# A change to a kernel

A Trainium2 kernel in Tile for eight cores. Each change is traced through the code before it is run; then its result is given, and at the end why.

## The inputs

From the reference program:

~~~python
D_MODEL = 1024
BATCH = 1
SEQ = 512
DEPTH = 2
GRID_W = 64
CTX_LEN = 256
D_MIX = D_MODEL
CONV_W = D_MIX // 4
CONV_GROUPS = 4
CONV_K = 31
GLA_W = D_MIX // 4
GLA_HEADS = 4
GLA_DV = GLA_W // GLA_HEADS
GLA_DK = GLA_DV // 2
GLA_RANK = 16
GLA_GATE_NORM = 16.0
GLA_CHUNK = 64
ATT_W = D_MIX - CONV_W - GLA_W
HEAD_DIM = 64
N_HEADS = ATT_W // HEAD_DIM
N_KV_HEADS = 2
Q_BLOCK = 128
ROPE_BASE = 10000.0
ROT_FREQS = HEAD_DIM // 4
D_FF = 2816
N_MOD = 9
EPS = 1e-6
IN_SIZES = (CONV_W, CONV_W, GLA_HEADS * GLA_DK, GLA_HEADS * GLA_DK, GLA_W, GLA_W,
            GLA_RANK, GLA_RANK, ATT_W, N_KV_HEADS * HEAD_DIM, N_KV_HEADS * HEAD_DIM)
IN_WIDTH = sum(IN_SIZES)
kernel_name = "hymba_style_conv_gla_gqa_macaron_dit"
_drawn_inputs = setup_float32
def setup_float32(seed: int = 0) -> dict:
    key = jax.random.key(0)
    ks = jax.random.split(key, 20)
    nrm = lambda k, shape, s: jax.random.normal(k, shape, jnp.float32) * s
    D = D_MODEL
    return {
        "x": nrm(ks[0], (BATCH, SEQ, D), 1.0),
        "c": nrm(ks[1], (BATCH, D), 1.0),
        "ctx": nrm(ks[2], (BATCH, CTX_LEN, D), 1.0),
        "c_ctx": nrm(ks[3], (D,), 1.0),
        "w_ada": nrm(ks[4], (DEPTH, D, N_MOD * D), 0.5 * D ** -0.5),
        "b_ada": nrm(ks[5], (DEPTH, N_MOD * D), 0.02),
        "g_norm": 1.0 + nrm(ks[6], (DEPTH, 3, D), 0.02),
        "w_ffn_in": nrm(ks[7], (DEPTH, 2, D, 2 * D_FF), D ** -0.5),
        "w_ffn_out": nrm(ks[8], (DEPTH, 2, D_FF, D), D_FF ** -0.5),
        "w_in": nrm(ks[9], (DEPTH, D, IN_WIDTH), D ** -0.5),
        "w_out": nrm(ks[10], (DEPTH, D_MIX, D), D_MIX ** -0.5),
        "w_dw": nrm(ks[11], (DEPTH, CONV_K, CONV_W), CONV_K ** -0.5),
        "b_dw": nrm(ks[12], (DEPTH, CONV_W), 0.02),
        "conv_norm_g": 1.0 + nrm(ks[13], (DEPTH, CONV_W), 0.02),
        "conv_norm_b": nrm(ks[14], (DEPTH, CONV_W), 0.02),
        "w_gla_gate": nrm(ks[15], (DEPTH, 2, GLA_RANK, GLA_HEADS * GLA_DK), GLA_RANK ** -0.5),
        "b_gla_gate": nrm(ks[16], (DEPTH, 2, GLA_HEADS * GLA_DK), 0.1),
        "gla_norm_g": 1.0 + nrm(ks[17], (DEPTH, GLA_HEADS, GLA_DV), 0.02),
        "q_norm_g": 1.0 + nrm(ks[18], (DEPTH, HEAD_DIM), 0.02),
        "k_norm_g": 1.0 + nrm(ks[19], (DEPTH, HEAD_DIM), 0.02),
    }
def setup_float32(seed=0):
    import zlib
    import numpy as np
    out = dict(_drawn_inputs(seed))
    spreads = {}
    factors = {'ctx': 2.811,
     'g_norm': 6.318,
     'b_dw': 43.465,
     'conv_norm_g': 64.0,
     'conv_norm_b': 64.0,
     'b_gla_gate': 8.0,
     'gla_norm_g': 8.0,
     'q_norm_g': 8.0,
     'k_norm_g': 8.0}
    for name, (base, spread) in spreads.items():
        noise = np.random.default_rng([zlib.crc32(name.encode()), seed]).standard_normal(out[name].shape)
        drawn = base * np.exp(spread * noise) if base else spread * noise
        out[name] = __import__('jax').numpy.asarray(drawn.astype(out[name].dtype))
    for name, factor in factors.items():
        out[name] = (out[name] * factor).astype(out[name].dtype)
    return out
def setup_inputs():
    return {k: jnp.asarray(v).astype(jnp.bfloat16) for k, v in setup_float32(0).items()}
~~~

## The kernel

This version passes the check below. Parts that the changes do not touch are left out, as marked.

~~~python
import math
import ml_dtypes
import numpy as np
import concourse.bass as bass
from concourse import mybir
BF = mybir.dt.bfloat16
HF = mybir.dt.float16
F32 = mybir.dt.float32
U8 = mybir.dt.uint8
AL = mybir.AluOpType
AF = mybir.ActivationFunctionType
X = mybir.AxisListType.X
G = [list(range(8))]
EPS = 1e-6
C3 = ("core_a", "core_b", "hbm")
MB = ((0, 128), (128, 128), (256, 96))
def input_shard_spec():
    return {
        "x": (None, None, C3),
        "ctx": (None, None, C3),
        "g_norm": (None, None, C3),
        "w_ffn_out": (None, None, C3, None),
        "w_out": (None, None, C3),
        "w_dw": (None, None, C3),
        "b_dw": (None, C3),
        "conv_norm_g": (None, C3),
        "conv_norm_b": (None, C3),
    }
def _consts():
    c = {}
    eye = np.eye(128, dtype=np.float32)
    rot = np.zeros((128, 128), np.float32)
    for hd in range(2):
        for ax in range(2):
# ... lines 35 to 44 left out
    sin = np.repeat(np.sin(ang)[:, :, None, :], 2, axis=2).reshape(512, 64).T
    cos = np.concatenate([cos, cos], 0)
    sin = np.concatenate([sin, sin], 0)
    c["h"] = np.concatenate([eye, rot, cos, sin], 1).astype(np.float16)
    sel2 = np.zeros((128, 2), np.float32)
    sel2[:64, 0] = 1
    sel2[64:, 1] = 1
    bo4 = np.zeros((128, 4), np.float32)
    for q in range(4):
        bo4[32 * q : 32 * q + 32, q] = 1
    id32 = np.tile(np.eye(32, dtype=np.float32), (4, 1))
    rep = np.zeros((128, 128), np.float32)
    rep[:32] = id32.T
    c["f"] = np.concatenate([eye, sel2, bo4, np.ones((128, 2), np.float32), id32, rep, np.kron(np.eye(2), np.ones((64, 64)))], 1).astype(ml_dtypes.bfloat16)
    selc = np.zeros((8, 128, 8), np.float32)
    for p in range(8):
        for r in range(8):
            if r // 2 == p // 2:
                selc[p, :, r] = 1
    c["selc"] = selc
    j = np.arange(128)[:, None]
    i = np.arange(128)[None, :]
    same = (j // 64) == (i // 64)
    m = np.stack([same & (j <= i), same & (j >= i)], 1)
    c["mask"] = m.astype(np.uint8)
    return c
class Sched:
    def __init__(self):
        self.t = 0.0
        self.dve = 0.0
        self.evt = {}
        self.gens = []
        self.n = 0
    def signal(self, key, lat=0.0):
        self.evt[key] = max(self.t, self.dve if lat < 0 else 0) + abs(lat)
    def spawn(self, gen, prio=1, delay=0.0):
        self.n += 1
        self.gens.append([prio, self.n, self.t + delay, None, gen])
    def ready(self, g):
        if g[3] is None:
            return g[2]
        return max(g[2], self.evt[g[3]]) if g[3] in self.evt else None
    def run(self, rec):
        while self.gens:
            cand = [(self.ready(g), g) for g in self.gens]
            cand = [(r, g) for r, g in cand if r is not None]
            assert cand, [g[3] for g in self.gens]
            now = [g for r, g in cand if r <= self.t]
            if not now:
                self.t = min(r for r, g in cand)
                continue
            g = min(now, key=lambda g: (g[0], g[1]))
            loc = g[4].gi_frame.f_locals if g[4].gi_frame else {}
            name = g[4].gi_code.co_name
            if name == "stream" or len(g) < 6:
                g[5:] = [name + "_".join(str(loc[v]) for v in ("c", "i", "j", "k", "n", "key", "js") if v in loc)]
            rec.label = g[5]
            try:
                r = next(g[4])
            except StopIteration:
                self.gens.remove(g)
                continue
            if isinstance(r, str):
                g[3] = r
                g[2] = self.t
                continue
            pe, dve, lat = r
            g[3] = None
            self.t += pe
            end = self.t
            if dve:
                self.dve = max(self.dve, self.t) + dve
                end = self.dve
            g[2] = end + lat
OFF = {
    "": -518, "stream0": -290, "stream2": 1, "stream0_0_0": 579, "stream1_0_0": -257, "stream2_0_0": -17,
    "ada_gen0_['mod00']_(0, 1)": 209, "ffn0_0_0": 82, "zeros": -701, "act_blockact0000": 299,
    "act_blockact0001": -660, "act_blockact0002": 1188, "ffn1_0_0": 212, "ada_gen0_['gate00']_(2,)": 57,
    "act_blockact1000": -578, "ffn_out0_0_0": -1782, "ada_gen0_['mod01']_(3, 4)": -533, "y_out": 148,
    "act_blockact1001": -451, "act_blockact1002": 1210, "ffn2_0_0": 544, "ffn_res0_0_0": -37,
    "act_blockact2000": 2894, "ffn_out1_0_0": 170, "prep": -239, "stream0_0_1": -13,
    "ada_gen0_['gate01']_(5,)": 642, "act_blockact2001": -2170, "act_blockact2002": -1664, "ffn_out2_0_0": -57,
    "ffn_res1_0_0": 1809, "stream1_0_1": -280, "win0_0": -696, "ffn_res2_0_0": -255, "vgate0_0": -37,
    "qkrope0_0": 270, "glu0_0": 1399, "stream2_0_1": -57, "conv0_256": 276, "win1_0": 1270,
    "ada_gen0_['mod02']_(6, 7)": 243, "ada_gen0_['gate02', 'ada0done']_(8,)": -200, "gla0_256": 182,
    "vgate1_0": 1563, "qkrope1_0": 372, "glu1_0": -454, "att0_0": 265, "win2_0": 370, "vgate2_0": 1978,
    "qkrope2_0": -63, "glu2_0": -1028, "conv0_512": 1600, "ada_gen1_['mod10']_(0, 1)": -435, "wout0_0": 352,
    "att1_0": 233, "att2_0": 2140, "gla0_512": 1689, "stream0_0_2": 24, "ffn0_0_1": 4841, "wout1_0": -574,
    "act_blockact0010": -101, "wout2_0": 25, "act_blockact0011": 4278, "act_blockact0012": 130, "stream1_0_2": 3,
    "stream2_0_2": 137, "ffn_out0_0_1": 395, "ada_gen1_['gate10']_(2,)": -428, "ada_gen1_['mod11']_(3, 4)": 297,
    "ffn1_0_1": 273, "ffn_res0_0_1": 164, "act_blockact1010": -793, "stream0_1_0": -1874,
    "act_blockact1011": -279, "act_blockact1012": 772, "ffn2_0_1": 3124, "ada_gen1_['gate11']_(5,)": -915,
    "ada_gen1_['mod12']_(6, 7)": -54, "ada_gen1_['gate12']_(8,)": -257, "act_blockact2010": 1276,
    "ffn_out1_0_1": 637, "act_blockact2011": 282, "act_blockact2012": -375, "ffn0_1_0": 137, "ffn_res1_0_1": 171,
    "act_blockact0100": 707, "ffn_out2_0_1": -774, "stream1_1_0": -811, "act_blockact0101": 27,
    "act_blockact0102": -308, "ffn_out0_1_0": -68, "ffn_res2_0_1": 1704, "stream2_1_0": 1232, "ffn1_1_0": 1490,
    "ffn_res0_1_0": -16, "act_blockact1100": -125, "act_blockact1101": -613, "act_blockact1102": 185,
    "stream0_1_1": -281, "ffn2_1_0": -6, "ffn_out1_1_0": -83, "act_blockact2100": -1301, "act_blockact2101": 834,
    "act_blockact2102": -769, "win0_1": 113, "ffn_res1_1_0": -16, "vgate0_1": -75, "qkrope0_1": -338,
    "stream1_1_1": -671, "ffn_out2_1_0": 590, "ffn_res2_1_0": 63, "win1_1": 284, "stream2_1_1": -3582,
    "vgate1_1": -1640, "qkrope1_1": 13, "glu1_1": -1441, "win2_1": -802, "vgate2_1": -1400, "qkrope2_1": -255,
    "glu2_1": 4, "conv1_512": -929, "att1_1": -1698, "att2_1": 2998, "gla1_512": -71, "wout1_1": 67,
    "wout2_1": 1283, "stream1_1_2": 449, "stream2_1_2": -369, "ffn1_1_1": -181, "act_blockact1110": -154,
    "act_blockact1111": 32, "act_blockact1112": 458, "ffn2_1_1": -82, "act_blockact2110": -498,
    "ffn_out1_1_1": -230, "act_blockact2111": 1599, "act_blockact2112": 79, "ffn_out2_1_1": 155,
    "ffn_res1_1_1": -26, "ffn_res2_1_1": -72,
}
class Rec:
    LN = 1280
    def __init__(self, nc, P):
        self.nc = nc
        self.ops = []
        self.acc = {}
        self.masks = {}
        self.tag = {}
        self.fixed = {}
    def region(self, ap):
        key = (ap.tensor.name, ap.offset, tuple(map(tuple, ap.ap)))
        if key in self.masks:
            return self.masks[key]
        row = self.rows[ap.tensor.name]
        p0, f0 = divmod(ap.offset, row)
        f0 = int(f0)
        dims = list(ap.ap)
        np_ = dims[0][1]
        m = 1
        for st, n in reversed(dims[1:]):
            if st == 0 or n == 1:
                continue
            if st < 0:
                f0 += st * (n - 1)
                st = -st
            if st == 1 and m == 1:
                m = (1 << n) - 1
                continue
            r = 0
            for k in range(n):
                r |= m << (k * st)
            m = r
        out = (ap.tensor.name, p0, p0 + np_, m << f0)
        self.masks[key] = out
        return out
    rows = {}
    def add(self, eng, fn, outs, ins, dur, lat, kind=None, fixed=None, dma=0.0):
        i = len(self.ops)
        o = dict(label=self.label, i=i, eng=eng, fn=fn, dur=dur, lat=lat, kind=kind, preds={}, succs=[], fixed=fixed, dma=dma)
        o["w"] = [self.region(a) for a in outs]
        o["r"] = [self.region(a) for a in ins]
        for isw, regs in ((False, o["r"]), (True, o["w"])):
            for t, p0, p1, m in regs:
                for j, jw, q0, q1, m2 in self.acc.get(t, ()):
                    if j == i or not (isw or jw):
                        continue
                    if t not in self.psum and (q1 <= p0 or p1 <= q0 or not (m & m2)):
                        continue
                    raw = jw and not isw
                    o["preds"][j] = o["preds"].get(j, False) or raw or (isw and jw)
        for t, p0, p1, m in o["r"]:
            self.acc.setdefault(t, []).append((i, False, p0, p1, m))
        for t, p0, p1, m in o["w"]:
            lst = self.acc.setdefault(t, [])
            if t in self.psum:
                lst[:] = [a for a in lst if not a[1] or a[0] == i]
                lst[:] = [a for a in lst if a[1]]
            lst[:] = [a for a in lst if not (a[2] >= p0 and a[3] <= p1 and (a[4] & ~m) == 0 and a[0] != i)]
            lst.append((i, True, p0, p1, m))
        self.ops.append(o)
        return o
    psum = set()
    label = ""
    def run(self, S, PO, SP, prio=None):
        ops = self.ops
        for o in ops:
            for j in o["preds"]:
                ops[j]["succs"].append(o["i"])
        self.release = {}
        for _ in range(self.passes):
            order, start, fin = self.plan(prio)
            self.release = {
                o["i"]: min((start[k] for k in o["succs"]), default=0.0) - self.ahead
                for o in ops if o["kind"] == "ld" and o["fixed"] is None
            }
        order, start, fin = self.plan(prio)
        self.issue(order, S, PO, SP)
    def plan(self, prio):
# ... lines 230 to 232 left out
        for o in reversed(ops):
            cp[o["i"]] = o["dur"] + o["lat"] + max((cp[k] for k in o["succs"]), default=0.0)
        tiles = {}
        for o in ops:
# ... lines 237 to 257 left out
        def pe_time(o, s_, commit=False):
            k = int((s_ + self.phase) // 3413.3)
            w = cols.get(k - 1, 0) >= 2975
            w2 = w and cols.get(k - 2, 0) >= 2975
            d = max(o["cols"] * (0.513 if w2 else 0.4167 if w else 0.8333), 26 if o["cols"] < 64 else 0)
            if s_ > free["PE"] + 5:
                d += o["mrows"] * (0.4167 if w else 0.8333)
            if commit:
                cols[k] = cols.get(k, 0) + o["cols"] * o["krows"] / 128
            return d
# ... lines 268 to 275 left out
        def ready(o):
            r = 0.0
            for j, hard in o["preds"].items():
                p = ops[j]
                if p["eng"] == o["eng"] and p["eng"] in ("PE",):
                    r = max(r, start[j])
                elif p["eng"] == o["eng"]:
                    r = max(r, fin[j] - p["lat"] + 120 if p["kind"] not in ("x", "ld") else fin[j])
                elif hard:
                    r = max(r, fin[j])
                else:
                    r = max(r, fin[j] - (p["lat"] if p["kind"] not in ("x", "ld") else 0) + 100)
            return r
        banks = [[t for t in {r[0] for r in o["w"] + o["r"]} if t in self.psum] for o in ops]
# ... lines 290 to 295 left out
        while avail:
# ... lines 297 to 300 left out
            for i in avail:
                o = ops[i]
                e = o["eng"]
                if e == "PE" and glue is not None and i != glue:
                    continue
                s_ = max(r0[i], free[e])
                ok = True
                for t in news[i]:
                    if t not in held:
                        tag = self.tag[t][0]
                        f = slots[tag]
                        if not f or nxt[tag] != gen[t]:
                            ok = False
                            break
                        s_ = max(s_, min(f))
                if not ok:
                    continue
                if e in ("DVE", "ACT"):
                    for t in banks[i]:
                        if t in port and port[t][0] != e:
                            s_ = max(s_, port[t][1] + 130)
                if o["kind"] == "ld" and o["fixed"] is None:
                    s_ = max(s_, dma - 1200, self.dma1, self.release.get(i, 0.0))
                elif o["kind"] in ("A", "B") and o["kind"] != table:
                    s_ += self.LN
# ... lines 326 to 329 left out
            assert bye, "no slot"
            best = min(bye.values())
            best = (best[0], best[1], best[2])
            s_, _, i = best
# ... lines 334 to 336 left out
            for t in {w[0] for w in o["w"]}:
                if t in self.tag and t not in held:
                    f = slots[self.tag[t][0]]
                    f.remove(min(f))
                    nxt[self.tag[t][0]] += 1
                    held[t] = 0.0
# ... lines 343 to 363 left out
            if o["kind"] == "x":
                free[e] = s_ + 60
                d0 = max(dma, s_ + 330)
                dma = d0 + o["dma"]
                fin[i] = dma + 480
            elif o["kind"] == "ld":
                if o["fixed"] is not None:
                    fin[i] = o["fixed"]
                else:
                    if gate is not None:
                        free["POOL"] = max(free["POOL"], s_) + 190
                    free[e] = s_ + 380
                    d0 = max(dma, s_ + 1200)
                    dma = d0 + o["dma"]
                    fin[i] = dma + 1000 + o["margin"]
# ... lines 379 to 384 left out
            for t in {r[0] for r in o["w"] + o["r"]}:
                left[t] -= 1
                if t in self.tag:
                    held[t] = max(held[t], fin[i] + 50)
                    if left[t] == 0:
                        slots[self.tag[t][0]].append(held[t])
# ... lines 391 to 395 left out
        assert sum(not isinstance(k, tuple) for k in order) == n
        self.makespan = max(fin)
        self.order = order
        self.start, self.fin = start, fin
        return order, start, fin
    def issue(self, order, S, PO, SP):
        ops = self.ops
        for k in order:
            if isinstance(k, tuple):
                if k[0] == "tab":
                    S.preload_act_table_set("silu_and_others" if k[1] == "A" else "natural_log_exp_and_others")
                elif k[2] is not None:
                    dst, src = ops[k[1]]["ldst"], ops[k[2]]["src"]
                    PO.tensor_scalar(out=first(dst), in0=first(src), scalar1=0.0, scalar2=None, op0=AL.mult)
            else:
                ops[k]["fn"]()
# ... lines 412 to 417 left out
def first(ap):
    while len(ap.shape) > 2:
        ap = ap[:, 0]
    return ap[0:1, 0:1]
class Eng:
    def __init__(self, rec, real, name):
        self.rec, self.real, self.name = rec, real, name
    def __getattr__(self, method):
        real, rec, name = self.real, self.rec, self.name
        def call(*a, **k):
# ... lines 428 to 440 left out
            if method == "matmul":
                f32 = a[1].dtype == F32
                dur, lat = max(26, nfree * 0.513) * (4 if f32 else 1), 198
            elif method == "transpose":
                dur, lat = max(26, nfree * 0.513), 198
            elif name == "ACT":
                nf = nfree
                dur, lat = (51 if ps_in else 95) + nf * 0.833, 140
                f = a[2] if len(a) > 2 else k.get("func")
                if method == "activation":
                    kind = "B" if f in (AF.Ln, AF.Exp) else "A" if f in (AF.Tanh, AF.Silu) else None
            elif name == "POOL":
                lat = 150
# ... lines 454 to 492 left out
def kernel(tc, ins, outs):
# ... lines 494 to 496 left out
    V, S, PE, PO = (
        Eng(rec, e, q) for e, q in ((nc.vector, "DVE"), (nc.scalar, "ACT"), (nc.tensor, "PE"), (nc.gpsimd, "POOL"))
    )
    SP = nc.sync
    SPR = Eng(rec, SP, "SP")
# ... lines 502 to 507 left out
    ET = mybir.EngineType
# ... lines 509 to 512 left out
    ):
        def known(t, shape, tag=None, bufs=1, psum=False):
            r = 1
            for q in shape[1:]:
                r *= q
            n = t[:].tensor.name
            rec.rows[n] = r
            if tag:
                rec.tag[n] = (tag, bufs)
            if psum:
                rec.psum.add(n)
            return t
        def pt(shape, dt, name):
            return known(P.tile(shape, dt, name=name, tag=name), shape)
        def wt(shape, dt, name, bufs=2):
            return known(W.tile(shape, dt, name=name, tag=name, bufs=bufs), shape, name, bufs)
        def wl(shape, dt, name, bufs=1):
            return known(P.tile(shape, dt, name=name, tag=name, bufs=bufs), shape, "P" + name, bufs)
        def ps_(shape, dt, name, bufs):
            return known(PS.tile(shape, dt, name=name, tag=name, bufs=bufs), shape, "PS" + name, bufs, True)
        def psf():
            return ps_([128, 2, 256], F32, "ff", 2)
        def psy():
            return ps_([128, 2, 256], F32, "yy", 2)
        def psm(dt=F32):
            return ps_([128, 512 if dt == F32 else 1024], dt, "mm", 4)
# ... lines 539 to 543 left out
        JS = ((0, 1, 2), (3, 4, 5, 6, 7, 8))
        clock = [2000.0]
        margin = [0.0]
        def load(o, s, eng=None, fixed=None, cost=None):
            if cost is None:
# ... lines 549 to 551 left out
                run = o.ap[-1][1] * (1 if o.ap[-1][0] == 1 else 0)
                nb = max(run, 1) * (4 if o.dtype == F32 else 1 if o.dtype == U8 else 2)
                if o.ap[-1][0] != 1:
                    rows *= o.ap[-1][1]
# ... lines 556 to 564 left out
        def go(lst, eng=None, fixed=False):
            for o, s in lst:
                load(o, s, eng, fixed)
        def alloc_ada(i):
            for h in range(2):
                t = wl([128, 8, len(JS[h]), 128], BF, f"wada{h}")
                for q, jj in enumerate(JS[h]):
                    wada[i, jj] = (t, q)
        def load_ada_ap(i, jj):
            t, q = wada[i, jj]
            return (
                t[:, :, q, :],
                ins["w_ada"][i].rearrange("(k p) c -> p k c", p=128)[:, :, bass.ds(pid * 128 + jj * 1024, 128)],
            )
        def load_ada(i, jj):
            go([load_ada_ap(i, jj)])
        SA = nc.scalar
# ... lines 582 to 593 left out
        def load_w1(i, k):
            t = w1[i, k] = wl([128, 8, 704], BF, "w1", 2)
            src = ins["w_ffn_in"][i, k].rearrange("(k p) c -> p k c", p=128)
            return [
                (t[:, :, 352 * u : 352 * u + 352], src[:, :, bass.ds(pid * 352 + 2816 * u, 352)]) for u in range(2)
            ]
        def load_w2(i, k):
            t = w2[i, k] = wl([128, 3, 1024], BF, "w2", 2)
            src = ins["w_ffn_out"][i, k]
            return [
                (t[:, 0:2, :], src[0:256].rearrange("(b p) c -> p b c", p=128)),
                (t[0:96, 2, :], src[256:352]),
            ]
        def load_wi(i):
            t = wi[i] = wl([128, 8, 480], BF, "wi")
            src = ins["w_in"][i].rearrange("(k p) c -> p k c", p=128)
            lst = []
            for o, n, off in (
                (0, 64, kvh * 64 + 1952), (64, 32, pid * 32 + 768), (96, 32, slice(1280, 1312)),
                (128, 64, pid * 64 + 1312), (192, 64, kvh * 64 + 1824), (256, 32, pid * 32 + 256),
                (288, 32, pid * 32 + 1024), (320, 32, pid * 32), (352, 32, head * 32 + 640),
(384, 32, head * 32 + 640), (416, 32, head * 32 + 512), (448, 32, head * 32 + 512),
            ):
                lst.append((t[:, :, o : o + n], src[:, :, off if isinstance(off, slice) else bass.ds(off, n)]))
            return lst
        def load_wo(i):
            t = wo[i] = wl([128, 8, 128], BF, "wo")
            src = ins["w_out"][i]
            return [
                (t[0:32], src[0:256].rearrange("(r p) c -> p r c", p=32)),
                (t[32:64], src[256:512].rearrange("(r p) c -> p r c", p=32)),
                (t[64:128], src[512:1024].rearrange("(r p) c -> p r c", p=64)),
            ]
        LQ = []
        counts = {}
        def done(key, n):
            counts[key] = counts.get(key, 0) + 1
            if counts[key] == n:
                sch.signal(key)
# ... lines 633 to 675 left out
        def small_loads():
# ... lines 677 to 705 left out
            return lst
        def prep():
            V.memset(rmask[:], 1.0)
            V.memset(rmask[:].rearrange("p (n c) -> p n c", c=64)[:, :, 0:1], 0.0)
# ... lines 710 to 727 left out
            V.tensor_copy(prmf[:], pp[:, 0:8])
            sch.signal("prep")
        scf = pt([128, 8, 2], F32, "scf")
        sct = pt([128, 8, 2], F32, "sct")
# ... lines 732 to 736 left out
        def ada_c():
            tp = psm(BF)
            PE.transpose(tp[:, 0:40], prow[:], identb[0:40, 0:40])
            V.tensor_copy(prow_t[:], tp[:, 0:40])
            V.tensor_scalar(
                out=scf[:], in0=prow_t[:, 0:16].rearrange("p (s k) -> p k s", s=2), scalar1=0.5, scalar2=None, op0=AL.mult
            )
            S.activation(sct[:], scf[:], AF.Tanh)
            V.scalar_tensor_tensor(out=scf[:], in0=sct[:], scalar=1.0, in1=scf[:], op0=AL.add, op1=AL.mult)
            V.tensor_copy(sc4[:, :, 0:2], scf[:])
            V.tensor_tensor(out=sc4[:, :, 2:4], in0=scf[:], in1=sc4[:, :, 0:2], op=AL.subtract)
        def ada(i, js):
# ... lines 749 to 753 left out
            m, g, gt = mod[i], gsc[i], gate[i]
            a, b = min(js), max(js) + 1
            pv = pa[:, 0:36].rearrange("p (j c) -> p j c", c=4)
            V.tensor_copy(m[:, a:b], pv[:, a:b, 0:2])
# ... lines 758 to 800 left out
        rsl = {n: pt([32, n], F32, f"rsl{n}") for n in (256, 512)}
        def zeros():
            yield (0, 0, 0)
            PO.memset(kaug[64:65, :], 1.0)
# ... lines 805 to 818 left out
        ):
            sems = list(cc.sems)
            def bcast(dst, src, **kw):
                s = sems.pop()
                def fn():
                    inc = cc.remote_dma_broadcast_einops(dst, src, remote_sem=s, **kw)
                    cc.wait_inc(s, inc, acquire=[dst])
                big = dst.free_size() if callable(getattr(dst, "free_size", None)) else 0
                rec.add("POOL", fn, [dst], [src], 60, 1800 if big > 200 else 500, "x", dma=1456 if big > 200 else 25)
            def hilo_b(src, n, w, rep):
                hl = wt([128, 2, 256], BF, "hlb")
                sb = src.unsqueeze(2).to_broadcast([n, w, rep])
                hv = hl[0:n, :, 0 : w * rep].rearrange("p h (w r) -> p h w r", r=rep)
                V.tensor_copy(hv[:, 0], sb)
                V.tensor_tensor(out=hv[:, 1], in0=sb, in1=hv[:, 0], op=AL.subtract)
                return hl
# ... lines 835 to 870 left out
            def act_block(a, b, mb, ps, key):
                th = wt([128, 256], F32, "th", bufs=3)
                S.activation(th[0:mb], ps[0:mb, 0, :], AF.Silu)
                yield (0, 0, 600)
                V.scalar_tensor_tensor(
                    out=a[0:mb, b, :], in0=th[0:mb], scalar=2.0**-6, in1=ps[0:mb, 1, :], op0=AL.mult, op1=AL.mult
                )
                pop(th)
                yield (0, 800, 100)
                sch.signal(key)
            def y_out(dst, py, s2):
                yield (0, 0, 100)
                S.copy(dst, py)
            def lock():
                lk[0] += 1
                return f"lk{lk[0] - 1}", f"lk{lk[0]}"
# ... lines 887 to 909 left out
            def ffn_out(c, i, k, a, uid):
# ... lines 911 to 914 left out
                for s2 in range(4):
                    py = psy()
                    for s in range(2):
                        o = 128 * (2 * s2 + s)
                        for b, (_, mb) in enumerate(MB):
                            PE.matmul(
                                py[:, s, :], w2[i, k][0:mb, b, o : o + 128], a[0:mb, b, :], start=b == 0, stop=b == 2
                            )
                    sch.spawn(y_out(ys[:, 2 * s2 : 2 * s2 + 2, :], py[:], s2), prio=0, delay=790)
                    yield (790, 0, 0)
                yield (0, 0, 150)
# ... lines 926 to 942 left out
            def vgate(c, i, A, full):
                vT = wt([128, 256], HF, "vT")
                S.copy(vT[:], A[:, 0, :])
                yield (0, 0, 600)
                tp = psm(HF)
# ... lines 948 to 951 left out
                T = slice(2 * c, 2 * c + 2)
                t3 = tp[:, 0:256].rearrange("p (t f) -> p t f", t=2)
                S.copy(vaug[:, T, :], t3[:, :, 0:64])
                S.copy(vgl[:, T, :], t3[:, :, 64:96])
                V.tensor_copy(vtok2[0:64, T, 0, :], t3[0:64, :, 64:96])
                V.tensor_copy(vtok2[64:128, T, 1, :], t3[64:128, :, 64:96])
                za = wt([64, 256], F32, "za")
                la = wt([64, 256], F32, "la")
                S.activation(za[:], pz[0:64, 0:256], AF.Abs, bias=bgf[:, i : i + 1])
                S.activation(za[:], za[:], AF.Exp, scale=-1.0)
                S.activation(la[:], pz[0:64, 0:256], AF.Relu, scale=-1.0, bias=bgf[:, 2 + i : 3 + i])
                S.activation(za[:], za[:], AF.Ln, bias=1.0)
                yield (300, 250, 2200)
                sch.signal(f"v{c}{i}")
# ... lines 966 to 974 left out
                dcs = wt([64, 4], F32, "dcs")
                S.activation(dcs[0:32], c3[0:32, :, 63], AF.Exp, scale=-1.0 / 16)
                S.activation(dcs[32:64], c3[32:64, :, 0], AF.Exp, scale=-1.0 / 16)
                ep = wt([128, 256], F32, "ep")
                em = wt([64, 256], F32, "em")
                S.activation(em[:], cs[:], AF.Exp, scale=1.0 / 16)
                if full:
                    S.activation(ep[64:128], cs[:], AF.Exp, scale=-1.0 / 16, bias=lnq[64:128])
                n0 = 4 * c
                PO.tensor_copy(
# ... lines 985 to 1009 left out
                kt_ = wt([128, 128], BF, "kt")
                S.copy(kt_[:], tp[:, 0:128])
                yield (150, 1000, 300)
                dp = psm()
# ... lines 1014 to 1025 left out
                dv = dp[0:64, 0:128].rearrange("p (n v) -> p v n", v=32)
                S.copy(dsb[0:32, :, n0 : n0 + 4], dv[0:32])
                S.copy(dsb[32:64, :, hi - 3 : hi + 1][:, :, ::-1], dv[32:64])
                if full:
                    for d in range(2):
# ... lines 1031 to 1036 left out
            def qkrope(c, i, A, full):
# ... lines 1038 to 1041 left out
                S.activation(sq[:], A[:, 1, :], AF.Square)
                S.activation(qg[:], A[:, 1, :], AF.Identity, scale=gqk[:, i : i + 1])
                yield (0, 0, 1000)
                ps = psm()
# ... lines 1046 to 1079 left out
            def glu(c, i, B):
                n = 256 if c == 0 else 512
                lo = 0 if c == 0 else 256 * (c - 1)
                sg = wt([32, 256], F32, "sg")
                S.activation(sg[:], B[0:32, 0, :], AF.Tanh, scale=0.5)
                S.activation(rsl[n][:, lo : lo + 256], B[32:64, 0, :], AF.Silu)
                yield (0, 0, 600)
                u0 = 4 + lo // 4
# ... lines 1088 to 1095 left out
            def win(c, i):
# ... lines 1097 to 1099 left out
                A = psf()
                def proj(dst, o, m):
                    for kt in range(8):
                        PE.matmul(dst, wi[i][:, kt, o : o + m], hT[c][:, kt, :], start=kt == 0, stop=kt == 7)
# ... lines 1104 to 1108 left out
                B = psf()
# ... lines 1110 to 1112 left out
                yield (2100 if full else 1050, 0, 0)
                S.copy(gks[c][:], B[:, 1, :])
                sch.signal(f"gk{c}{i}", 500)
                if full:
# ... lines 1117 to 1142 left out
            def att(c, i):
# ... lines 1144 to 1149 left out
                for q in range(2):
                    m2 = wt([128, 2], F32, "m2")
                    for h0 in range(0, nk * 128, 512):
                        w = min(512, nk * 128 - h0)
                        ps = psm()
                        PE.matmul(
                            ps[:, 0:w], qaug[c][0:64, 128 * q : 128 * q + 128], kaug[0:64, h0 : h0 + w], start=True, stop=True
                        )
                        V.tensor_reduce(out=m2[:, h0 // 512 : h0 // 512 + 1], in_=ps[:, 0:w], axis=X, op=AL.max)
                    if nk == 2:
                        V.tensor_scalar(out=mneg[:, q : q + 1], in0=m2[:, 0:1], scalar1=-1.0, scalar2=None, op0=AL.mult)
                    else:
                        V.tensor_scalar(
                            out=mneg[:, q : q + 1], in0=m2[:, 0:1], scalar1=m2[:, 1:2], scalar2=-1.0, op0=AL.max, op1=AL.mult
                        )
                    yield (70 * nk, 150 * nk + 150, 0)
# ... lines 1166 to 1171 left out
                for k in range(nk // 2):
# ... lines 1173 to 1178 left out
                    S.activation(
                        pT[:, 2 * k : 2 * k + 2, :].rearrange("p a b -> p (a b)"), ps[:], AF.Exp
                    )
                    yield (270, 0, 400)
# ... lines 1183 to 1186 left out
                for q in range(2):
                    for k in range(nk):
                        PE.matmul(
                            rb[:, 256 + q : 257 + q], pT[:, k, 128 * q : 128 * q + 128], onesh[:], start=k == 0, stop=k == nk - 1
                        )
                rc = wt([128, 2], F32, "rc")
                V.reciprocal(rc[:], rb[:, 256:258])
                yield (300, 100, 0)
                po = psm()
                for k in range(nk):
                    PE.matmul(po[64:128, 0:256], vaug[:, k, :], pT[:, k, :], start=k == 0, stop=k == nk - 1)
                yield (135 * nk, 0, 0)
                for t in range(2):
                    PE.matmul(
                        rb[64:128, 128 * t : 128 * t + 128], rc[:, t : t + 1].to_broadcast([128, 64]), identf[:],
                        start=True, stop=True,
                    )
                os_ = wt([128, 256], F32, "os")
                S.copy(os_[64:128], po[64:128, 0:256])
                yield (300, 0, 300)
                V.tensor_tensor(out=mixs[n][64:128, lo : lo + 256], in0=os_[64:128], in1=rb[64:128, 0:256], op=AL.mult)
                yield (0, 350, 0)
                sch.signal(f"att{c}{i}")
            def conv(n, i):
                U = n // 4
                mx = mixs[n]
                for c in (0,) if n == 256 else (1, 2):
                    yield f"c{c}{i}"
                yield "prep"
                pc = psm()
                for b in range(9):
                    PE.matmul(pc[:, 0:U], cw[i][:, b, :], hph[n][:, b : b + U], start=b == 0, stop=b == 8)
                yf = wt([128, 128], F32, "yf")
                yb = wt([128, 2, 128], BF, "yb")
                yield (600, 0, 100)
                S.activation(yf[:, 0:U], pc[:, 0:U], AF.Identity, scale=0.5, bias=prmf[:, i : i + 1])
                S.activation(yb[:, 1, 0:U], yf[:, 0:U], AF.Square)
                S.copy(yb[:, 0, 0:U], yf[:, 0:U])
                yield (0, 0, 900)
                ps = psm()
                for g in range(2):
                    PE.matmul(ps[0:U, 4 * g : 4 * g + 4], yb[:, g, 0:U], bo4, start=True, stop=True)
                V.tensor_copy(mst[U][:], ps[0:U, 0:8])
                bcast(mrv[U][:], mst[U][:], repeat="R p t -> S p R t")
                yield (100, 100, 1200)
                sm = wt([128, 8, 8], F32, "sm")
                V.tensor_tensor(
                    out=sm[0:U], in0=mrv[U][:].rearrange("p r t -> p t r"),
                    in1=selc[0:U].unsqueeze(1).to_broadcast([U, 8, 8]), op=AL.mult,
                )
                bc = wt([128, 8], F32, "bc")
                V.tensor_reduce(out=bc[0:U], in_=sm[0:U], axis=X, op=AL.add)
                V.tensor_scalar(out=bc[0:U], in0=bc[0:U], scalar1=1.0 / 64, scalar2=None, op0=AL.mult)
                m2_ = wt([128, 4], F32, "m2_")
                V.tensor_tensor(out=m2_[0:U], in0=bc[0:U, 0:4], in1=bc[0:U, 0:4], op=AL.mult)
                V.tensor_tensor(out=bc[0:U, 4:8], in0=bc[0:U, 4:8], in1=m2_[0:U], op=AL.subtract)
                V.tensor_scalar(out=bc[0:U, 4:8], in0=bc[0:U, 4:8], scalar1=0.0, scalar2=EPS, op0=AL.max, op1=AL.add)
                PO.tensor_tensor(out=bc[0:U, 4:8], in0=bc[0:U, 4:8], in1=mhalf[0:U, 0:4], op=AL.pow)
                yield (0, 800, 1500)
                hl = hilo_b(bc[0:U], U, 8, 32)
                pb = psm()
                for g in range(2):
                    for q in range(2):
                        PE.matmul(
                            pb[:, g * 128 : g * 128 + U], hl[0:U, q, 128 * g : 128 * g + 128], identb[0:U, 0:U],
                            start=q == 0, stop=q == 1,
                        )
                yield (0, 700, 0)
                V.tensor_tensor(out=yf[:, 0:U], in0=yf[:, 0:U], in1=pb[:, 0:U], op=AL.subtract)
                V.tensor_tensor(out=yf[:, 0:U], in0=yf[:, 0:U], in1=pb[:, 128 : 128 + U], op=AL.mult)
                V.tensor_scalar(
                    out=yf[:, 0:U], in0=yf[:, 0:U], scalar1=prmf[:, 2 + i : 3 + i], scalar2=prmf[:, 4 + i : 5 + i],
                    op0=AL.mult, op1=AL.add,
                )
                yield (0, 700, 0)
                for s in range(4):
                    r = slice(32 * s, 32 * s + 32)
                    S.activation(mx[0:32].rearrange("p (u s) -> p s u", s=4)[:, 3 - s], yf[r, 0:U], AF.Silu)
                yield (0, 0, 900)
                sch.signal(f"conv{n}{i}")
            def gla(n, i):
                chunks = (0,) if n == 256 else (1, 2)
                tiles = range(2) if n == 256 else range(2, 6)
                nt = len(tiles)
                mx = mixs[n]
                for c in chunks:
                    yield f"s{c}{i}"
                yield "prep"
                states(0 if n == 256 else 1, i)
                yield (0, 1300, 100)
                pg = psm()
                for T in tiles:
                    o = 128 * (T - tiles[0])
                    for d in range(2):
                        PE.matmul(pg[0:32, o : o + 128], vgl[:, T, :], at[:, T, d, :], start=d == 0, stop=False)
                    for q in range(2):
                        ch = 2 * T + q
                        PE.matmul(
                            pg[0:32, o + 64 * q : o + 64 * q + 64], sst[:, ch, :], qe[:, 64 * ch : 64 * ch + 64],
                            start=False, stop=q == 1,
                        )
                yield (nt * 250, 0, 100)
                o2 = wt([32, 512], BF, "o2", bufs=1)
                S.activation(o2[:, 0:n], pg[0:32, 0:n], AF.Square)
                og = wt([32, 512], F32, "og", bufs=1)
                V.scalar_tensor_tensor(
                    out=og[:, 0:n], in0=pg[0:32, 0:n], scalar=prmf[0:32, 6 + i : 7 + i], in1=rsl[n][:], op0=AL.mult, op1=AL.mult
                )
                yield (0, 600, 0)
                ps = psm()
                for t in range(nt):
                    PE.matmul(ps[:, t : t + 1], o2[:, 128 * t : 128 * t + 128], onesb[0:32], start=True, stop=True)
                V.tensor_copy(gst[nt][:], ps[:, 0:nt])
                bcast(grv[nt][:], gst[nt][:], repeat="R p t -> S p R t")
                yield (100, 100, 1200)
                sm = wt([128, 4, 8], F32, "gsm")
                V.tensor_tensor(
                    out=sm[:, 0:nt], in0=grv[nt][:].rearrange("p r t -> p t r"),
                    in1=selc[:].unsqueeze(1).to_broadcast([128, nt, 8]), op=AL.mult,
                )
                gv = wt([128, 4], F32, "gv")
                V.tensor_reduce(out=gv[:, 0:nt], in_=sm[:, 0:nt], axis=X, op=AL.add)
                V.tensor_scalar(out=gv[:, 0:nt], in0=gv[:, 0:nt], scalar1=1.0 / 64, scalar2=EPS, op0=AL.mult, op1=AL.add)
                PO.tensor_tensor(out=gv[:, 0:nt], in0=gv[:, 0:nt], in1=mhalf[:, 0:nt], op=AL.pow)
                yield (0, 350, 1300)
                hl = wt([128, 2, 4], BF, "hl4")
                V.tensor_copy(hl[:, 0, 0:nt], gv[:, 0:nt])
                V.tensor_tensor(out=hl[:, 1, 0:nt], in0=gv[:, 0:nt], in1=hl[:, 0, 0:nt], op=AL.subtract)
                pb = psm()
                for t in range(nt):
                    for q in range(2):
                        PE.matmul(
                            pb[0:32, 128 * t : 128 * t + 128], hl[:, q, t : t + 1].to_broadcast([128, 32]), identb,
                            start=q == 0, stop=q == 1,
                        )
                yield (130 * nt, 200, 100)
                for h in range(n // 256):
                    f = slice(256 * h, 256 * h + 256)
                    V.tensor_tensor(out=mx[32:64, f], in0=og[:, f], in1=pb[0:32, f], op=AL.mult)
                yield (0, 700, 0)
                sch.signal(f"gla{n}{i}")
            def wout(c, i):
                n = 256 if c == 0 else 512
                lo = 0 if c == 0 else 256 * (c - 1)
                st = 1 if c == 0 else 0
                yield f"att{c}{i}"
                yield f"conv{n}{i}"
                yield f"gla{n}{i}"
                bcast(mixT[c][:], mixs[n][:, lo : lo + 256], repeat="R p f -> S p R f")
                yield (0, 0, 2300)
                yield f"wo{i}"
                yield f"gate{i}1"
                py = psy()[:].rearrange("p a b -> p (a b)")
# ... lines 1340 to 1391 left out
            def ada_gen(i, js, key, lat=0):
                yield (0, 0, lat)
                ada(i, js)
                yield (300, 600, 0)
                for k in key:
                    sch.signal(k)
            def q_ada(i, js, keys, need=None):
                if need:
                    LQ.append([0, lambda: alloc_ada(i), need, None])
                for jj in js:
                    LQ.append([1460, (lambda jj=jj: [load_ada_ap(i, jj)]), None, None])
                LQ.append([0, lambda: sch.spawn(ada_gen(i, js, keys, 2500), prio=1), None, None])
            def q_load(fn, cost, need=None, key=None):
                LQ.append([cost, fn, need, key])
            q_ada(0, (2,), ["gate00"])
            q_ada(0, (3, 4), ["mod01"])
            sl = small_loads()
            q_load(lambda: sl[0:1], 900)
# ... lines 1410 to 1412 left out
            q_load(lambda: sl[11:], 2200)
            LQ.append([0, lambda: sch.spawn(prep(), prio=1, delay=3000), None, None])
            q_load(lambda: load_wo(0), 1500, None, "wo0")
            q_ada(0, (5,), ["gate01"])
            q_load(lambda: load_w1(0, 1), 4400)
            q_load(lambda: load_w2(0, 1), 2200, None, "w01")
            q_ada(0, (6, 7), ["mod02"])
            q_ada(0, (8,), ["gate02", "ada0done"])
            q_ada(1, (0, 1), ["mod10"], "ada0done")
            q_load(lambda: load_w1(1, 0), 4400, "ffnall00")
            q_load(lambda: load_w2(1, 0), 2200, None, "w10")
            q_ada(1, (2,), ["gate10"])
            q_ada(1, (3, 4), ["mod11"])
            q_ada(1, (5,), ["gate11"])
            q_ada(1, (6, 7), ["mod12"])
            q_ada(1, (8,), ["gate12"])
            q_load(lambda: load_wi(1), 6000, "winall0", "wi1")
            q_load(lambda: load_wo(1), 1500, "woall0", "wo1")
# ... lines 1431 to 1435 left out
            ada_c()
            sch.spawn(ada_gen(0, (0, 1), ["mod00"], 4000), prio=0)
            for c in range(3):
                sch.spawn(stream(c), prio=1, delay=2500)
            sch.spawn(zeros(), prio=1, delay=12000)
            sch.run(rec)
            rec.dma0, rec.dma1 = clock[0], 6300.0
# ... lines 1443 to 1448 left out
~~~

## The check

Each version is built for the chip and then run in the instruction-level simulator with its race detector on. The run must end, and the outputs must be finite and agree with the reference within bounds. A version can fail by a data race, a semaphore race, a deadlock, NaN or inf, wrong values, a read of memory that it has not written, or a refusal by the build. The simulator fills memory that was never written with NaN and refuses most reads of bytes that still belong to an earlier tile. Tile gives a tile its slot at its first write; tiles of one tag take their slots in the order in which the code first writes them, while other ready work may be reordered; a deadlock over slots is found when the kernel is built. The race detector takes semaphore waits and drains, with what follows from them, as order. Queue order serves between TensorE's matmuls and transposes, except in the row-tile case below; on another engine it does not order a compute instruction's write after an earlier compute instruction's read, whatever the distance. It also counts as data races, when nothing orders them, two engines on one PSUM bank and 32-partition quadrant, reads included; two matmuls from different row tiles of one tiling mode into one bank and quadrant; and two Pool instructions in which different Q7 cores both read or both write the same 16 partitions, the cores being counted from each operand's start partition. A wait on an engine's compute instruction covers its earlier compute instructions. Most reads of SBUF or PSUM bytes last written under another tensor's name are refused, padding included.

## Change 1, to the kernel above

~~~diff
--- before.py
+++ after.py
@@ -117,37 +117,36 @@
                 end = self.dve
             g[2] = end + lat
 OFF = {
-    "": -518, "stream0": -290, "stream2": 1, "stream0_0_0": 579, "stream1_0_0": -257, "stream2_0_0": -17,
-    "ada_gen0_['mod00']_(0, 1)": 209, "ffn0_0_0": 82, "zeros": -701, "act_blockact0000": 299,
-    "act_blockact0001": -660, "act_blockact0002": 1188, "ffn1_0_0": 212, "ada_gen0_['gate00']_(2,)": 57,
-    "act_blockact1000": -578, "ffn_out0_0_0": -1782, "ada_gen0_['mod01']_(3, 4)": -533, "y_out": 148,
-    "act_blockact1001": -451, "act_blockact1002": 1210, "ffn2_0_0": 544, "ffn_res0_0_0": -37,
-    "act_blockact2000": 2894, "ffn_out1_0_0": 170, "prep": -239, "stream0_0_1": -13,
-    "ada_gen0_['gate01']_(5,)": 642, "act_blockact2001": -2170, "act_blockact2002": -1664, "ffn_out2_0_0": -57,
-    "ffn_res1_0_0": 1809, "stream1_0_1": -280, "win0_0": -696, "ffn_res2_0_0": -255, "vgate0_0": -37,
-    "qkrope0_0": 270, "glu0_0": 1399, "stream2_0_1": -57, "conv0_256": 276, "win1_0": 1270,
-    "ada_gen0_['mod02']_(6, 7)": 243, "ada_gen0_['gate02', 'ada0done']_(8,)": -200, "gla0_256": 182,
-    "vgate1_0": 1563, "qkrope1_0": 372, "glu1_0": -454, "att0_0": 265, "win2_0": 370, "vgate2_0": 1978,
-    "qkrope2_0": -63, "glu2_0": -1028, "conv0_512": 1600, "ada_gen1_['mod10']_(0, 1)": -435, "wout0_0": 352,
-    "att1_0": 233, "att2_0": 2140, "gla0_512": 1689, "stream0_0_2": 24, "ffn0_0_1": 4841, "wout1_0": -574,
-    "act_blockact0010": -101, "wout2_0": 25, "act_blockact0011": 4278, "act_blockact0012": 130, "stream1_0_2": 3,
-    "stream2_0_2": 137, "ffn_out0_0_1": 395, "ada_gen1_['gate10']_(2,)": -428, "ada_gen1_['mod11']_(3, 4)": 297,
-    "ffn1_0_1": 273, "ffn_res0_0_1": 164, "act_blockact1010": -793, "stream0_1_0": -1874,
-    "act_blockact1011": -279, "act_blockact1012": 772, "ffn2_0_1": 3124, "ada_gen1_['gate11']_(5,)": -915,
-    "ada_gen1_['mod12']_(6, 7)": -54, "ada_gen1_['gate12']_(8,)": -257, "act_blockact2010": 1276,
-    "ffn_out1_0_1": 637, "act_blockact2011": 282, "act_blockact2012": -375, "ffn0_1_0": 137, "ffn_res1_0_1": 171,
-    "act_blockact0100": 707, "ffn_out2_0_1": -774, "stream1_1_0": -811, "act_blockact0101": 27,
-    "act_blockact0102": -308, "ffn_out0_1_0": -68, "ffn_res2_0_1": 1704, "stream2_1_0": 1232, "ffn1_1_0": 1490,
-    "ffn_res0_1_0": -16, "act_blockact1100": -125, "act_blockact1101": -613, "act_blockact1102": 185,
-    "stream0_1_1": -281, "ffn2_1_0": -6, "ffn_out1_1_0": -83, "act_blockact2100": -1301, "act_blockact2101": 834,
-    "act_blockact2102": -769, "win0_1": 113, "ffn_res1_1_0": -16, "vgate0_1": -75, "qkrope0_1": -338,
-    "stream1_1_1": -671, "ffn_out2_1_0": 590, "ffn_res2_1_0": 63, "win1_1": 284, "stream2_1_1": -3582,
-    "vgate1_1": -1640, "qkrope1_1": 13, "glu1_1": -1441, "win2_1": -802, "vgate2_1": -1400, "qkrope2_1": -255,
-    "glu2_1": 4, "conv1_512": -929, "att1_1": -1698, "att2_1": 2998, "gla1_512": -71, "wout1_1": 67,
-    "wout2_1": 1283, "stream1_1_2": 449, "stream2_1_2": -369, "ffn1_1_1": -181, "act_blockact1110": -154,
-    "act_blockact1111": 32, "act_blockact1112": 458, "ffn2_1_1": -82, "act_blockact2110": -498,
-    "ffn_out1_1_1": -230, "act_blockact2111": 1599, "act_blockact2112": 79, "ffn_out2_1_1": 155,
-    "ffn_res1_1_1": -26, "ffn_res2_1_1": -72,
+    "": -2450, "stream0": -198, "stream1": 410, "stream2": 713, "stream0_0_0": 527, "stream1_0_0": -569,
+    "stream2_0_0": 6, "ada_gen0_['mod00']_(0, 1)": 41, "ffn0_0_0": 51, "zeros": -6, "act_blockact0000": 1075,
+    "act_blockact0001": -949, "act_blockact0002": 1057, "ffn1_0_0": -359, "ada_gen0_['gate00']_(2,)": -251,
+    "act_blockact1000": -1152, "ffn_out0_0_0": -610, "ada_gen0_['mod01']_(3, 4)": 514, "act_blockact1001": -24,
+    "act_blockact1002": 1169, "ffn2_0_0": 478, "ffn_res0_0_0": 66, "act_blockact2000": 3836, "ffn_out1_0_0": -413,
+    "prep": 150, "stream0_0_1": -96, "ada_gen0_['gate01']_(5,)": 1107, "act_blockact2001": 103,
+    "act_blockact2002": -2951, "ffn_out2_0_0": 49, "ffn_res1_0_0": 469, "stream1_0_1": -1844, "win0_0": -1972,
+    "ffn_res2_0_0": -2366, "vgate0_0": 170, "qkrope0_0": 554, "glu0_0": 595, "stream2_0_1": -1643,
+    "conv0_256": 1172, "win1_0": 3295, "ada_gen0_['mod02']_(6, 7)": 506,
+    "ada_gen0_['gate02', 'ada0done']_(8,)": 117, "gla0_256": 156, "vgate1_0": 2043, "qkrope1_0": 837,
+    "glu1_0": 2503, "att0_0": 634, "win2_0": 2012, "vgate2_0": 2256, "qkrope2_0": -745, "glu2_0": -72,
+    "conv0_512": 794, "ada_gen1_['mod10']_(0, 1)": -1559, "wout0_0": -964, "att1_0": -36, "att2_0": 6146,
+    "gla0_512": 1751, "stream0_0_2": 220, "ffn0_0_1": 6260, "wout1_0": 244, "act_blockact0010": 197,
+    "wout2_0": -8, "act_blockact0011": 7119, "act_blockact0012": -864, "stream1_0_2": -1053, "stream2_0_2": -308,
+    "ffn_out0_0_1": -239, "ada_gen1_['gate10']_(2,)": -236, "ada_gen1_['mod11']_(3, 4)": -255, "ffn1_0_1": -1015,
+    "ffn_res0_0_1": 62, "act_blockact1010": 673, "stream0_1_0": -135, "act_blockact1011": -312,
+    "act_blockact1012": 296, "ffn2_0_1": 3958, "ada_gen1_['gate11']_(5,)": -811,
+    "ada_gen1_['mod12']_(6, 7)": -1522, "ada_gen1_['gate12']_(8,)": -1271, "act_blockact2010": -155,
+    "ffn_out1_0_1": 263, "act_blockact2011": -89, "act_blockact2012": -37, "ffn0_1_0": 603, "ffn_res1_0_1": 465,
+    "act_blockact0100": -553, "ffn_out2_0_1": 268, "stream1_1_0": -1379, "act_blockact0101": 305,
+    "act_blockact0102": -322, "ffn_out0_1_0": -359, "ffn_res2_0_1": -170, "stream2_1_0": -649, "ffn1_1_0": 1351,
+    "ffn_res0_1_0": -325, "act_blockact1100": 283, "act_blockact1101": -144, "act_blockact1102": 2107,
+    "stream0_1_1": -593, "ffn2_1_0": 176, "ffn_out1_1_0": -1088, "act_blockact2100": 455, "act_blockact2102": -39,
+    "win0_1": -430, "ffn_res1_1_0": -14, "vgate0_1": -985, "stream1_1_1": -2119, "ffn_out2_1_0": 1741,
+    "ffn_res2_1_0": -301, "win1_1": 365, "stream2_1_1": -840, "vgate1_1": -2283, "qkrope1_1": 318, "glu1_1": 145,
+    "win2_1": 183, "vgate2_1": -1344, "qkrope2_1": 714, "glu2_1": 229, "conv1_512": 128, "att1_1": 1446,
+    "att2_1": 1874, "gla1_512": 459, "wout1_1": -247, "wout2_1": -100, "stream1_1_2": 847, "stream2_1_2": -526,
+    "ffn1_1_1": -1708, "act_blockact1110": -334, "act_blockact1111": 510, "act_blockact1112": -2234,
+    "ffn2_1_1": -869, "act_blockact2110": -303, "ffn_out1_1_1": 261, "act_blockact2111": -589,
+    "act_blockact2112": -841, "ffn_out2_1_1": -273, "ffn_res1_1_1": -893, "ffn_res2_1_1": 26,
 }
 class Rec:
     LN = 1280
@@ -1259,9 +1258,15 @@
                     op0=AL.mult, op1=AL.add,
                 )
                 yield (0, 700, 0)
+                ey = wt([128, 128], F32, "ey")
+                V.tensor_scalar(out=ey[:, 0:U], in0=yf[:, 0:U], scalar1=-40.0, scalar2=None, op0=AL.max)
+                S.activation(ey[:, 0:U], ey[:, 0:U], AF.Exp, scale=-1.0)
+                S.activation(ey[:, 0:U], ey[:, 0:U], AF.Ln, bias=1.0)
+                S.activation(ey[:, 0:U], ey[:, 0:U], AF.Exp, scale=-1.0)
+                V.tensor_tensor(out=yf[:, 0:U], in0=yf[:, 0:U], in1=ey[:, 0:U], op=AL.mult)
                 for s in range(4):
                     r = slice(32 * s, 32 * s + 32)
-                    S.activation(mx[0:32].rearrange("p (u s) -> p s u", s=4)[:, 3 - s], yf[r, 0:U], AF.Silu)
+                    S.copy(mx[0:32].rearrange("p (u s) -> p s u", s=4)[:, 3 - s], yf[r, 0:U])
                 yield (0, 0, 900)
                 sch.signal(f"conv{n}{i}")
             def gla(n, i):
~~~

### Trace

1. The hunks in order.
 - Hunk 1 replaces the table `OFF`. Keys such as `"stream1"` are added, and `"y_out"`, `"act_blockact2101"` and `"qkrope0_1"` are dropped. It touches the issue order, and names no buffer, bank, semaphore or shape.
 - Hunk 2, in `conv`, adds a tile `ey` of [128,128] F32 under the new tag `ey`, with the default `bufs=2`.
 - It adds one VectorE `tensor_scalar` from `yf` to `ey`, three ScalarE activations in place on `ey`, and one VectorE `tensor_tensor` in place on `yf`.
 - It replaces the four `AF.Silu` activations by four `S.copy` calls with the same output and input slices.

2. Dropped keys: can a lookup of `OFF` fail? The lookup line is in a part that is left out. The labels are built by `name + "_".join(str(loc[v]) ...)`, and a stream is spawned by `for c in range(3): sch.spawn(stream(c), ...)`. Before it binds further names its label is therefore "stream0", "stream1" or "stream2". The old table held "stream0" and "stream2" only. The same holds for "act_block" labels: the new table lacks "act_blockact2101" just as the old one lacked "stream1". Whether a stream records an operation under its short label lies in unseen code, so this evidence is strong but not complete. The printed lines show no indexing that would raise.

3. Does a new priority order break a dependence? `Rec.add` builds `preds` from regions: for every overlap in which either side writes, the earlier operation enters `preds`. PSUM tensors conflict on the whole tensor, because the partition and mask test is skipped when `t in self.psum`. `OFF` cannot remove an edge. Semaphores come from Tile at the issued order, so read-after-write and write-after-read waits follow whichever order `issue` emits.

4. Can the new order deadlock on slots? In `plan` an operation that first touches a tagged tile needs `nxt[tag] == gen[t]` and a free slot, otherwise `ok = False`. A slot returns when `left[t] == 0`, after the last planned access. The emitted order therefore opens each generation only after an earlier tile of its slot has had all its accesses emitted, so no instruction waits for a release issued behind it. A dead end would meet `assert bye, "no slot"` while building. Nothing printed shows such a state. The new tag is taken in step 6.

5. Can the new order disturb the cross-core broadcasts? `s = sems.pop()` runs when `bcast` is called, in recording order, so each broadcast has a semaphore of its own. All cores build one program, so their Pool orders agree. Reuse of a receive buffer, say `mrv[128]`: core A's layer-1 write needs layer-0 `mixT` data from core B. B's `mixs` follows B's `conv` result, which derives through `sm` from B's read of `mrv[128]`. That chain is data, not priority, and `ey` lengthens it without cutting it. The two broadcasts printed in `conv` and `gla` stand ahead of the new lines or in another generator. The suspicion closes on the data chain.

6. The slots of `ey`. `conv` runs for (n=256, i=0), (512, 0) and (512, 1), giving three generations on two slots. In trip 1, U=64 and slot 0 is used; in trip 2, U=128 and slot 1; in trip 3, U=128 and the first slot to be freed. The last reader of generation 1 is its `tensor_tensor`, whose other inputs come from earlier lines of the same trip. It never needs generation 3. No cycle of slots arises. Growth is 2 × 512 B = 1 KiB per partition. The whole total cannot be formed from the printed lines, and the growth is small.

7. Who writes `ey` before it is read? `V.tensor_scalar(out=ey[:, 0:U], ...)` is the first write, over 128 partitions and U columns. Every later access is `ey[:, 0:U]` on the same partitions. In trip 1, columns 64 to 127 stay unwritten and are never read. `yf[:, 0:U]` was written by the Identity activation and three VectorE operations above. No stale or unwritten byte is read.

8. Ordering of the new chain: VectorE writes `ey`, ScalarE rewrites it three times, VectorE reads it and writes `yf`, ScalarE copies `yf`. The Trainium skill's VectorE page warns that same-engine program order does not make a read-after-write safe. Here `yf` is written by the scale-and-shift and read by the next two VectorE instructions, and three activations chain on `ey`. Both pass through Tile-tracked tiles, so Tile inserts the waits. The `tensor_tensor` output equals its in0 element for element, with no shifted overlap. Both inputs start at partition 0, so the quadrant hang does not apply.

9. Legality. `op0=AL.max` with an immediate and `scalar2=None` is an ordinary `tensor_scalar`. `Exp` with `scale=-1.0` and `Ln` with `bias=1.0` use the forms that `vgate` uses on `za`. The copy reads `yf[r, 0:U]` at partitions 32s and writes partitions 0 to 31: starts 0, 32, 64 and 96, the extents of the former activation. All operands are in SBUF.

10. Activation tables. `kind = "B" if f in (AF.Ln, AF.Exp)` covers all three new functions, and "B" preloads `natural_log_exp_and_others`; the skill's ScalarE page says that set holds both exp and ln. The copy has no kind, and that page lists copy as filler in every set. A missing table entry is thus closed.

11. Values. `conv_norm_g` is near 64, so y may reach a few hundred.
 - At y=-250 the clamp gives -40, exp(40) ≈ 2.35e17, adding 1 leaves it, ln gives 40, exp(-40) ≈ 4.2e-18. The product is about -1e-15, against a true silu of practically 0.
 - At y=-40 the product is about -1.7e-16.
 - At y=0 the chain is 1, ln 2, 0.5, and the product is 0.
 - At y=250, exp(-250) underflows to 0, ln(1)=0, exp(0)=1, and the product is 250.
 - No infinity appears, because the largest exponential is 2.35e17, well inside fp32. The product is y·sigmoid(y). The multiply uses the unclamped `yf`, as it should.

 Is the exp error harmful? The skill puts it at a few hundred ULP, about 1e-5 relative, below bf16 rounding.

12. Where the copies land: `[:, 3 - s]` for s=0..3 takes phases 3, 2, 1, 0 with U columns each, filling 4U = n columns of `mx[0:32]`. For U=64 that is 256, for U=128 it is 512. `sch.signal(f"conv{n}{i}")` still follows, and `wout` reads `mixs` with a recorded dependence.

13. Weighing. No fault was found. The riskiest new access is ScalarE's in-place chain on `ey` between two VectorE instructions; it closes by `ey[:, 0:U]` being one tracked tile with a complete first write. What remains open is the unseen `OFF` lookup, the 1 KiB of space and the `no slot` assertion under the new order. The forecast is that the version passes.

Verdict before the run: it passes the check (chance of passing: 86 in 100).

### Result

The version passed the check.

## Why change 1 passed

A near version produced NaN or inf:

~~~text
concourse.bass_interp.WorkerFailure: Worker process crashed during simulation: 1 (exit code 1), 2 (exit code 1), 3 (exit code 1), 4 (exit code 1), 5 (exit code 1), 6 (exit code 1), 7 (exit code 1), 8 (exit code 1)
Worker 1 raised bass_rust.NonfiniteError: dt.float32@yf_320_set:[[128, 128], [1, 64]]_acted has 745 nonfinite elements, 9.09423828125%
(The other workers' errors are in this exception's `raised`, and on stderr.)
~~~

From that version to this one (the hunks that bear on the fault; one other is left out):

~~~diff
--- before.py
+++ after.py
@@ -1261,7 +1260,9 @@
                 yield (0, 700, 0)
                 ey = wt([128, 128], F32, "ey")
-                S.activation(ey[:, 0:U], yf[:, 0:U], AF.Exp, scale=-1.0)
-                V.tensor_scalar(out=ey[:, 0:U], in0=ey[:, 0:U], scalar1=1e30, scalar2=1.0, op0=AL.min, op1=AL.add)
-                V.tensor_tensor(out=yf[:, 0:U], in0=yf[:, 0:U], in1=ey[:, 0:U], op=AL.divide)
+                V.tensor_scalar(out=ey[:, 0:U], in0=yf[:, 0:U], scalar1=-40.0, scalar2=None, op0=AL.max)
+                S.activation(ey[:, 0:U], ey[:, 0:U], AF.Exp, scale=-1.0)
+                S.activation(ey[:, 0:U], ey[:, 0:U], AF.Ln, bias=1.0)
+                S.activation(ey[:, 0:U], ey[:, 0:U], AF.Exp, scale=-1.0)
+                V.tensor_tensor(out=yf[:, 0:U], in0=yf[:, 0:U], in1=ey[:, 0:U], op=AL.mult)
                 for s in range(4):
                     r = slice(32 * s, 32 * s + 32)
~~~

The place most likely to break was the first new exponential. After scale and shift, `yf` has a spread of about 64, since `conv_norm_g` is about 64. fp32 exp overflows above about 88.7, so exp(-y) is inf for every y below about -88.7, or z below about -1.39. That is roughly 8 percent of normal values.

The line that keeps it finite is `V.tensor_scalar(out=ey[:, 0:U], in0=yf[:, 0:U], scalar1=-40.0, scalar2=None, op0=AL.max)`. With it the largest exponential is exp(40), about 2.35e17.

The near version ran `S.activation(ey[:, 0:U], yf[:, 0:U], AF.Exp, scale=-1.0)` on the unclamped `yf` and bounded the result only afterwards with `AL.min` at 1e30. Its message counts 745 nonfinite elements in a 128 by 64 view of `yf`: 745 of 8192 is 9.094 percent, and 64 columns means U=64, the n=256 pass. The share fits the overflow estimate. A divide by a number between 1 and about 1e30 leaves `yf` finite, and the other operations on all 128 partitions of `yf` stand unchanged in the version that passed, so the exponential of `yf` is the site. The `_acted` in the message fits this, though the message does not name the instruction.

The deciding rule comes from the message: a nonfinite value on the way is refused, even where a later instruction would bound it. Whether `AL.min` would have repaired it on a chip: not run.

The trace in hindsight. The forecast was right. Step 11 decided it: it traced the clamp at -40, the bound of 2.35e17 and the multiply by the unclamped `yf`. Step 13 ranks the in-place chain on `ey` as the riskiest access, while the near run places the danger in the range of the exponential that step 11 had closed. Steps 2 and 4 rested partly on left-out lines, and step 10 on the unprinted place where the table preload is queued. The pass settles for the build and simulator the doubts left open there: the `OFF` lookup, the 1 KiB for `ey` and the `"no slot"` assertion.

To carry over. When an activation is rebuilt from exponentials, work out the largest argument from the scale of the inputs and check that the bound stands before the exponential, since this checker refuses an inf that a later `min` would remove.
